# A change to a kernel

A Trainium2 kernel in raw Bass. Each change is traced through the code before it is run; then its result is given, and at the end why.

## The inputs

From the reference program:

~~~python
D_MODEL = 1024
BATCH = 1
SEQ = 256
DEPTH = 2
N_MIXERS = 2
N_HEADS = 16
HEAD_DIM = D_MODEL // N_HEADS
D_ATTN = N_HEADS * HEAD_DIM
DILATED_GROUPS = ((128, 1), (512, 4), (2048, 16))
N_GROUPS = len(DILATED_GROUPS)
BLOCK = 128
D_FF = 7 * D_MODEL // 2
N_EXPERTS = 8
TOP_K = 2
RMS_EPS = 1e-6
kernel_name = 'hybrid_dilated_stickbreaking_moe'
_drawn_inputs = setup_inputs
def setup_inputs(seed: int = 0) -> dict:
    key = jax.random.key(seed)
    ks = jax.random.split(key, 14)
    n_a = (DEPTH + 1) // 2
    n_b = DEPTH // 2
    def w(k, shape, fan_in):
        return jax.random.normal(k, shape, jnp.float32) * (fan_in ** -0.5)
    return {
        'x': jax.random.normal(ks[0], (BATCH, SEQ, D_MODEL), jnp.float32),
        'mix_norm': 1.0 + 0.02 * jax.random.normal(ks[1], (DEPTH, D_MODEL), jnp.float32),
        'ffn_norm': 1.0 + 0.02 * jax.random.normal(ks[2], (DEPTH, D_MODEL), jnp.float32),
        'dil_w_in': w(ks[3], (n_a, D_MODEL, N_GROUPS * 3 * D_ATTN), D_MODEL),
        'dil_w_out': w(ks[4], (n_a, D_ATTN, D_MODEL), D_ATTN),
        'sb_w_qkv': w(ks[5], (n_b, D_MODEL, 3 * D_ATTN), D_MODEL),
        'sb_w_out': w(ks[6], (n_b, D_ATTN, D_MODEL), D_ATTN),
        'ffn_w_gate_up': w(ks[7], (n_a, D_MODEL, 2 * D_FF), D_MODEL),
        'ffn_w_down': w(ks[8], (n_a, D_FF, D_MODEL), D_FF),
        'moe_w_router': w(ks[9], (n_b, D_MODEL, N_EXPERTS), D_MODEL),
        'moe_w_gate_up': w(ks[10], (n_b, N_EXPERTS, D_MODEL, 2 * D_FF), D_MODEL),
        'moe_w_down': w(ks[11], (n_b, N_EXPERTS, D_FF, D_MODEL), D_FF),
        'final_norm': 1.0 + 0.02 * jax.random.normal(ks[12], (D_MODEL,), jnp.float32),
    }
def setup_inputs(seed=0):
    import zlib
    import numpy as np
    out = dict(_drawn_inputs(seed))
    spreads = {}
    factors = {}
    for name, (base, spread) in spreads.items():
        noise = np.random.default_rng([zlib.crc32(name.encode()), seed]).standard_normal(out[name].shape)
        drawn = base * np.exp(spread * noise) if base else spread * noise
        out[name] = __import__('jax').numpy.asarray(drawn.astype(out[name].dtype))
    for name, factor in factors.items():
        out[name] = (out[name] * factor).astype(out[name].dtype)
    return out
~~~

## The kernel

This version passes the check below. Parts that the changes do not touch are left out, as marked.

~~~python
import numpy as np
import concourse.bass as bass
from concourse import mybir
from concourse.alu_op_type import AluOpType as ALU
from contextlib import ExitStack
F32 = mybir.dt.float32
F32R = mybir.dt.float32r
I32 = mybir.dt.int32
ACT = mybir.ActivationFunctionType
AX = mybir.AxisListType
P = 128
T = 256
TT = T // P
D = 1024
KT = D // P
H, DH = 16, 64
G = 3
FF = 3584
NE = 8
QUARTERS, QH = 4, 4
QN = QH * DH
SEEN = 3 * P
EPS = 1e-6
MASKED = 1e30
SK, SN = 4, 512
RAW, SPLIT = 6, 3
GU_CHUNKS = FF // 256
DOWN_GROUPS = FF // (SK * P)
DIL_UNITS = 3 * G
SB_UNITS = 3
OUT_SLABS = 4
FFN_SLABS = 2 * GU_CHUNKS + 2 * DOWN_GROUPS
DENSE_SLABS = QUARTERS * (DIL_UNITS + SB_UNITS) + 2 * OUT_SLABS + FFN_SLABS
def adjacent_tile(k):
    return slice((k // SK) * SK * P + k % SK, (k // SK + 1) * SK * P, SK)
def plain_tile(k):
# ... lines 37 to 39 left out
    def __init__(self, sem, start=0):
        self.sem, self.n, self.turn, self.per = sem, start, None, 0
    def step(self, by=1):
        self.n += by
        return by
# ... lines 45 to 56 left out
class Slabs:
    def __init__(self):
        self.s = 0
    def next(self):
        s, self.s = self.s, self.s + 1
        return s % RAW, s % SPLIT
def trunk(nc, x, mix_norm, ffn_norm, dil_w_in, dil_w_out, sb_w_qkv, sb_w_out, ffn_w_gate_up, ffn_w_down,
          moe_w_router, moe_w_gate_up, moe_w_down, final_norm, out):
    ctx = ExitStack()
    with ctx:
        at = [nc.sbuf_base + (-nc.sbuf_base) % 64]
        def place(name, shape, dt=F32, offset=None):
            size = int(np.prod(shape[1:])) * 4
            if offset is None:
                offset, at[0] = at[0], at[0] + size + (-size) % 64
            return nc.alloc_sbuf_tensor_at(name, shape, dt, offset=offset)
# ... lines 73 to 77 left out
        x_hi = place("x_hi", [P, KT, T], F32R)
        x_lo_at = at[0]
        x_lo = place("x_lo", [P, KT, T], F32R)
# ... lines 81 to 84 left out
        before = place("before", [P, P])
# ... lines 86 to 89 left out
        rstd = place("rstd", [P, TT])
        mean = place("mean", [P, TT])
        guess = place("guess", [P, TT], I32)
        newton = place("newton", [P, TT])
        region = at[0]
        a_qT = place("a_qT", [P, 2, G, 2 * T])
        a_kT = place("a_kT", [P, 2, G, 2 * T])
        a_v = place("a_v", [P, 2, G, TT * QN])
        a_s = place("a_s", [P, 2, G, SEEN])
        a_pT = place("a_pT", [P, 2, SEEN])
# ... lines 100 to 115 left out
        y_hi = place("y_hi", [P, KT, T], F32R)
        y_lo = place("y_lo", [P, KT, T], F32R)
        b_l = place("b_l", [P, 2, 3 * P])
        b_sp = place("b_sp", [P, 2, 3 * P])
        b_z = place("b_z", [P, 2, 3 * P])
# ... lines 121 to 131 left out
        yg = place("yg", [P, D])
        pick = place("pick", [P, TT, P])
# ... lines 134 to 139 stand in the diff
        slot_of = place("slot_of", [P, TT, 2 * NE + 1])
        gate_of = place("gate_of", [P, TT, 2 * NE + 1])
# ... lines 142 to 147 left out
        bank = [ctx.enter_context(nc.psum_tensor(f"bank{b}", [P, 512], F32)) for b in range(8)]
        def sem(name):
            return ctx.enter_context(nc.semaphore(name))
        raw_full = [sem(f"raw_full{i}") for i in range(RAW)]
        s_hi = sem("hi_made")
        s_split = sem("split_made")
        s_free = sem("split_free")
# ... lines 155 to 164 left out
        s_xlo = sem("xlo_made")
        s_qkv = sem("qkv_read")
        s_h = sem("h_made")
        s_scores = sem("scores_made")
        s_scread = sem("scores_read")
# ... lines 170 to 172 left out
        s_pTread = sem("pT_read")
# ... lines 174 to 186 left out
        s_arg = sem("arg_made")
        s_att = sem("att_made")
        s_o = sem("o_made")
# ... lines 190 to 195 stand in the diff
        s_e2 = sem("gate_exp_made")
        s_rank = sem("rank_made")
# ... lines 198 to 234 left out
        def _(sp):
            slabs = Slabs()
            free = Count(s_split)
            def load(src, narrow=False):
                slot, _ = slabs.next()
                free.step()
                sp.wait_ge(s_split, free.now())
                dst = raw[:, slot].rearrange("p k (a n) -> p (k a) n", a=2) if narrow else raw[:, slot]
                sp.dma_start(dst, src).then_inc(raw_full[slot], 16)
# ... lines 244 to 251 stand in the diff
            def load_gate_up(w):
                for j in range(GU_CHUNKS):
# ... lines 254 to 261 left out
            sp.dma_start(h[:, :, :], x[0].rearrange("(t p) d -> p t d", p=P)).then_inc(s_x, 16)
# ... lines 263 to 279 left out
            sp.wait_ge(s_routed, 1)
            turns = sp.value_load(turns_i[0:1, 0:1], min_val=NE, max_val=2 * NE)
            with sp.If(turns > NE):
                with sp.Fori(0, NE) as e:
                    free.enter(e, FFN_SLABS)
                    load_expert(e)
# ... lines 286 to 291 stand in the diff
        @block.gpsimd
        def _(pool):
# ... lines 294 to 361 left out
        def _(act):
            slabs, c = Slabs(), counts_of()
            filled = [Count(s) for s in raw_full]
            done = Count(s_free, SPLIT)
            def hi():
                a, b = slabs.next()
                filled[a].step(16)
                act.wait_ge(raw_full[a], filled[a].now())
                c[s_free].step()
                act.wait_ge(s_free, c[s_free].now())
                nc.scalar.activation(w_hi[:, b], raw[:, a], ACT.Copy).then_inc(s_hi, c[s_hi].step())
            c[s_free].n = 0
            def norm():
                c[s_ssq].step()
                for t in range(TT):
                    ins = nc.scalar.activation(squares[:, t], h[:, t], ACT.Square, accum_out=ssq[:, t:t + 1])
                ins.then_inc(s_ssq, 1)
            def x_hi_parts():
                for b in range(4):
                    c[s_xT].step()
                    act.wait_ge(s_xT, c[s_xT].now())
# ... lines 383 to 401 stand in the diff
                nc.scalar.activation(dst, bank[(done.n - SPLIT - 1) % 2][:, :], ACT.Copy,
                                     scale=scale).then_inc(s_qkv, c[s_qkv].step())
# ... lines 404 to 409 left out
            def keep_transposed(n):
                for g in range(G):
                    m = n * G + g
# ... lines 413 to 419 stand in the diff
                        ahead()
                        g, part = divmod(u, 3)
                        if q >= 2 and u == 0:
                            act.wait_ge(s_pv, (q - 1) * QH * G)
# ... lines 424 to 431 left out
                    elif u // 2 < QH:
                        probabilities(n)
# ... lines 434 to 443 stand in the diff
            x_hi_parts()
            def gate(j):
                done.step(2)
                act.wait_ge(s_free, done.now())
# ... lines 448 to 451 left out
                nc.scalar.activation(f_hi[:, 2 * j:2 * j + 2].rearrange("p a t -> p (a t)"), f_h[:, j % 2],
                                     ACT.Copy).then_inc(s_fhi, 1)
# ... lines 454 to 465 left out
            def log_part(n):
# ... lines 467 to 469 left out
                nc.scalar.activation(b_l[:, n % 2], bank[2 + n % 2][:, 0:SEEN], ACT.Abs).then_inc(s_astep, step.step())
# ... lines 471 to 474 left out
            def head_slot(n):
                if n < H:
                    log_part(n)
                if 0 <= n - 1 < H:
                    m = n - 1
                    act.wait_ge(s_arg, m + 1)
                    if m >= 2:
                        act.wait_ge(s_o, m - 1)
                    nc.scalar.activation(b_att[:, m % 2], b_z[:, m % 2], ACT.Exp).then_inc(s_att, 1)
# ... lines 484 to 490 stand in the diff
                    dst = (b_qT[:, 2 * q:2 * q + 2].rearrange("p b t -> p (b t)"),
                           b_kT[:, 2 * q:2 * q + 2].rearrange("p b t -> p (b t)"), b_v[:, q])[u]
# ... lines 493 to 510 stand in the diff
                for b in range(2):
                    c[s_xg].step()
                    act.wait_ge(s_xg, c[s_xg].now())
                    nc.scalar.activation(
                        g_hi[:, 4 * b:4 * b + 4].rearrange("p k s -> p (k s)"), bank[6 + b][:, :], ACT.Copy).then_inc(s_ghi, c[s_ghi].step())
            tokens_hi()
            with act.Fori(0, turns) as item:
# ... lines 518 to 521 left out
                def silu(j):
                    done.step(2)
                    act.wait_ge(s_free, done.now())
                    act.wait_ge(s_mread, c[s_mread].now(1 if j >= 2 else 0))
                    nc.scalar.activation(m_sg[:, j % 2], bank[j % 2][:, 0:256], ACT.Silu).then_inc(s_msilu, c[s_msilu].step())
                    c[s_mread].step()
                def hidden_hi(j):
                    c[s_mT].step()
                    act.wait_ge(s_mT, c[s_mT].now())
# ... lines 531 to 555 stand in the diff
                for n in range(2):
                    ins = nc.scalar.activation(yg[:, n * SN:(n + 1) * SN], bank[4 + n][:, :], ACT.Copy)
# ... lines 558 to 567 left out
        def _(dve):
            slabs, c = Slabs(), counts_of()
            done = Count(s_free, SPLIT)
            def lo():
                a, b = slabs.next()
                c[s_hi].step()
                dve.wait_ge(s_hi, c[s_hi].now())
                nc.vector.tensor_tensor(w_lo[:, b], raw[:, a], w_hi[:, b].bitcast(F32),
                                                          ALU.subtract).then_inc(s_split, c[s_split].step())
            n_norm = [0]
            steps = Count(s_nstep)
            def inverse_root():
                def link(ins):
                    ins.then_inc(s_nstep, steps.step())
                    dve.wait_ge(s_nstep, steps.now())
                link(nc.vector.tensor_scalar(mean[:, :], ssq[:, :], 1.0 / D, EPS, ALU.mult, ALU.add))
                link(nc.vector.tensor_scalar(guess[:, :], mean[:, :].bitcast(I32), 1, None, ALU.logical_shift_right))
# ... lines 585 to 592 stand in the diff
                n = n_norm[0]
                n_norm[0] += 1
                dve.wait_ge(s_ssq, n + 1)
                inverse_root()
                dve.wait_ge(s_gain[n % 2], 16 * (n // 2 + 1))
                for half in range(2):
                    cols = slice(half * SN, (half + 1) * SN)
                    for t in range(TT):
                        ins = nc.vector.scalar_tensor_tensor(out=hn[:, t, cols], in0=h[:, t, cols],
                                                             scalar=rstd[:, t:t + 1], in1=gains[:, n % 2, cols],
                                                             op0=ALU.mult, op1=ALU.mult)
                    ins.then_inc(s_hn, 1)
            def x_lo_parts():
                for b in range(4):
                    k = slice(2 * b, 2 * b + 2)
                    c[s_xhi].step()
                    dve.wait_ge(s_xhi, c[s_xhi].now())
# ... lines 610 to 634 stand in the diff
                nc.vector.tensor_scalar(m, d_int[:, :], stride - 1, None, ALU.bitwise_and).then_inc(s_dint, 1)
                dve.wait_ge(s_dint, 3 * (g - 1) + 1)
                nc.vector.tensor_scalar(a_s[:, 1, g - 1], m, 0.0, MASKED, ALU.not_equal,
                                        ALU.mult).then_inc(s_dint, 1)
# ... lines 639 to 648 stand in the diff
                    m = n * G + g
                    dve.wait_ge(s_scores, m + 1)
# ... lines 651 to 657 stand in the diff
                    ins = nc.vector.tensor_reduce(nmax[:, n % 2, qt:qt + 1], a_s[:, n % 2, :, cols], AX.XY, ALU.max,
                                                  negate=True)
                ins.then_inc(s_max, 1)
            def finish_head(n):
                dve.wait_ge(s_pv, (n + 1) * G)
                nc.vector.reciprocal(zinv[:, :], zsum[:, n % 2]).then_inc(s_zinv, 1)
                dve.wait_ge(s_zinv, n + 1)
                nc.vector.tensor_tensor(hn[:, :, n * DH:(n + 1) * DH],
                                        bank[7][:, 0:TT * DH].rearrange("p (a d) -> p a d", a=TT),
                                        zinv[:, :].unsqueeze(2).to_broadcast([P, TT, DH]), ALU.mult).then_inc(s_y, 1)
            for q in range(QUARTERS + 1):
                for u in range(DIL_UNITS):
# ... lines 670 to 678 left out
                    elif u // 2 < QH - 1:
                        bias_scores(n + 1)
# ... lines 681 to 693 stand in the diff
                dve.wait_ge(s_silu, j + 1)
                if j >= 2:
                    dve.wait_ge(s_flo, j - 1)
                nc.vector.tensor_tensor(f_h[:, j % 2], f_sg[:, j % 2], bank[4 + 2 * (j % 2) + 1][:, :],
                                        ALU.mult).then_inc(s_gu, 1)
# ... lines 699 to 705 left out
            dve.wait_ge(s_free, done.now())
            for t in range(TT):
                for n in range(2):
                    cols = slice(n * SN, (n + 1) * SN)
                    ins = nc.vector.tensor_tensor(h[:, t, cols], h[:, t, cols], bank[2 * t + n][:, :], ALU.add)
# ... lines 711 to 714 left out
            def head_slot(n):
                if n < H:
                    dve.wait_ge(s_astep, 3 * (n + 1))
                    if n >= 2:
                        dve.wait_ge(s_cum, n - 1)
                    z = bank[2 + n % 2][:, 0:SEEN]
                    nc.vector.scalar_tensor_tensor(out=b_sp[:, n % 2], in0=z, scalar=0.0, in1=b_l[:, n % 2],
                                                   op0=ALU.max, op1=ALU.add).then_inc(s_sp, 1)
                    if n >= 2:
                        dve.wait_ge(s_att, n - 1)
                    nc.vector.tensor_tensor(b_z[:, n % 2], z, hide[:, :], ALU.add).then_inc(s_zread, 1)
                if 0 <= n - 1 < H:
# ... lines 727 to 754 stand in the diff
                ins.then_inc(s_rstep, route.step())
                dve.wait_ge(s_rstep, route.now())
            def over_experts(v):
                return v[:, :].unsqueeze(2).to_broadcast([P, TT, NE])
            def first_of_max(lg, m, cand1, one):
# ... lines 760 to 762 left out
                link(nc.vector.tensor_reduce(small[cand1][:, :], r["cand"][:, :, :], AX.X, ALU.max))
                link(nc.vector.tensor_tensor(r[one][:, :, :], r["rev"][:, :, :], over_experts(small[cand1]),
# ... lines 765 to 771 stand in the diff
            first_of_max("lg2", "m2", "c2", "one2")
            link(nc.vector.tensor_tensor(small["d"][:, :], small["m2"][:, :], small["m1"][:, :], ALU.subtract))
            nc.vector.tensor_tensor(r["took"][:, :, :], r["one1"][:, :, :], r["one2"][:, :, :],
                                    ALU.add).then_inc(s_took, 1)
# ... lines 776 to 780 left out
            link(nc.vector.tensor_tensor(r["tmp"][:, :, :], r["one2"][:, :, :], over_experts(small["w2"]), ALU.mult))
# ... lines 782 to 792 left out
            nc.vector.tensor_scalar(turns_i[:, :], turns_f[:, :], float(NE), None, ALU.add).then_inc(s_routed, 1)
            dve.wait_ge(s_routed, 1)
            turns = dve.value_load(turns_i[0:1, 0:1], min_val=NE, max_val=2 * NE)
# ... lines 796 to 801 left out
            def tokens_lo():
                for b in range(2):
# ... lines 804 to 806 left out
                    nc.vector.tensor_tensor(
                        g_lo[:, k].rearrange("p k s -> p (k s)"), bank[6 + b][:, :],
                        g_hi[:, k].rearrange("p k s -> p (k s)").bitcast(F32), ALU.subtract).then_inc(s_glo, c[s_glo].step())
            def add_expert(t):
                for n in range(2):
                    cols = slice(n * SN, (n + 1) * SN)
                    c[s_scat].step()
                    dve.wait_ge(s_scat, c[s_scat].now())
                    nc.vector.tensor_tensor(h[:, t, cols], h[:, t, cols], bank[6 + n][:, :], ALU.add).then_inc(s_added, c[s_added].step())
# ... lines 816 to 818 left out
            with dve.Fori(0, turns) as item:
                c.enter(ITEM, item)
                def hidden(j):
                    c[s_msilu].step()
                    dve.wait_ge(s_msilu, c[s_msilu].now())
                    dve.wait_ge(s_mT, c[s_mT].now(1 if j >= 2 else 0))
                    nc.vector.tensor_tensor(m_h[:, j % 2], m_sg[:, j % 2], bank[j % 2][:, 256:512],
                                                              ALU.mult).then_inc(s_mread, c[s_mread].step())
                    c[s_mT].step()
                def hidden_lo(j):
                    k = slice(2 * j, 2 * j + 2)
                    c[s_mhi].step()
                    dve.wait_ge(s_mhi, c[s_mhi].now())
                    nc.vector.tensor_tensor(
# ... lines 833 to 849 stand in the diff
                                                          gate_of[:, t, bass.ds(item, 1)], ALU.is_equal, ALU.mult)
# ... lines 851 to 867 stand in the diff
            add_expert(0)
            add_expert(1)
            norm()
        @block.tensor
        def _(pe):
            slabs, c = Slabs(), counts_of()
            split = Count(s_split, RAW)
            def matmul(*a, **k):
                return nc.tensor.matmul(*a, **k)
            def next_slab():
                _, b = slabs.next()
                c[s_split].step()
                pe.wait_ge(s_split, c[s_split].now())
                return b
            def three(dst, left, right, start, stop):
                (lh, ll), (rh, rl) = left, right
                matmul(dst, lh, rh, start=start, stop=False)
                matmul(dst, ll, rh, start=False, stop=False)
                return matmul(dst, lh, rl, start=False, stop=stop)
            def wait_tile(k):
                if k % 2 == 0 and new_x[0]:
                    c[s_xlo].step()
                    pe.wait_ge(s_xlo, c[s_xlo].now())
                    new_x[0] -= 1
            new_x = [0]
            def unit(dst, features):
# ... lines 894 to 896 left out
                for k in range(KT):
                    wait_tile(k)
                    for a in range(2):
                        out_ = dst[:, a * T:(a + 1) * T]
                        cols = slice(a * P, (a + 1) * P)
# ... lines 902 to 904 left out
                        else:
                            (sh, sl), (mh, ml) = (x_hi[:, k, cols], x_lo[:, k, cols]), (hi_[:, k], lo_[:, k])
                        matmul(out_, sh, mh, start=first, stop=False, **two)
# ... lines 908 to 922 stand in the diff
                    for kl in range(SK):
                        k = kh * SK + kl
# ... lines 925 to 933 left out
                    ins.then_inc(s_free, c[s_free].step())
            def transpose_pair(b, dst, cols):
                for kk in range(2):
                    for t in range(TT):
                        ins = nc.tensor.transpose(dst[:, kk * T + t * P:kk * T + (t + 1) * P],
                                                  hn[:, t, cols(2 * b + kk)], ident[:, :])
                ins.then_inc(s_xT, c[s_xT].step())
# ... lines 941 to 947 left out
            nc.tensor.sem_inc(s_free, SPLIT)
            pe.wait_ge(s_const, 2)
            transpose_x(plain_tile)
            tiles = ((slice(0, P), slice(0, P)), (slice(P, T), slice(0, P)), (slice(P, T), slice(P, T)))
            def qk_part(tile, n, g, tok):
# ... lines 953 to 974 stand in the diff
                m, (q, i) = n * G + g, divmod(n, QH)
                pe.wait_ge(s_pTread, m + 1)
                if g == 0 and n >= 1:
                    pe.wait_ge(s_y, n)
                for a, (qt, kt) in enumerate(((0, 0), (1, 0), (1, 1))):
                    v = a_v[:, q % 2, g, kt * QN + i * DH:kt * QN + (i + 1) * DH]
# ... lines 981 to 986 stand in the diff
                        if q * DIL_UNITS + u >= 2:
# ... lines 988 to 990 left out
                    if q == 0:
                        continue
# ... lines 993 to 1027 stand in the diff
                if j >= 2:
                    pe.wait_ge(s_gu, j - 1)
                by_features([bank[4 + 2 * (j % 2) + n] for n in range(2)])
            pe.wait_ge(s_gu, GU_CHUNKS)
            for kg in range(DOWN_GROUPS):
                pe.wait_ge(s_flo, 2 * kg + 2)
                for half in range(2):
                    b = next_slab()
                    for kl in range(SK):
                        k = kg * SK + kl
                        for t in range(TT):
                            tok = slice(t * P, (t + 1) * P)
                            ins = three(bank[2 * t + half][:, :], (f_hi[:, k, tok], f_lo[:, k, tok]),
                                        (w_hi[:, b, kl], w_lo[:, b, kl]), start=k == 0, stop=k == FF // P - 1)
                    ins.then_inc(s_free, c[s_free].step())
# ... lines 1043 to 1046 left out
            def head_slot(n):
                if n < H:
                    if n >= 2:
                        pe.wait_ge(s_zread, n - 1)
                    z = bank[2 + n % 2]
                    matmul(z[:, 0:T], head_part(b_kT, n, slice(0, P)), head_part(b_qT, n, slice(0, T)), start=True,
                           stop=True)
                    matmul(z[:, T:SEEN], head_part(b_kT, n, slice(P, T)), head_part(b_qT, n, slice(P, T)), start=True,
                           stop=True).then_inc(s_z, 1)
# ... lines 1056 to 1074 stand in the diff
                                     stop=kt == 1)
                    ins.then_inc(s_o, 1)
            read = QUARTERS * DIL_UNITS
            for q in range(QUARTERS):
                for u in range(SB_UNITS):
# ... lines 1080 to 1083 left out
                    if m in HEADS_AFTER:
                        pe.wait_ge(s_qkv, read + q * SB_UNITS)
# ... lines 1086 to 1111 stand in the diff
            took = r["took"]
            matmul(bank[5][:, 0:NE], before[:, :], took[:, 0], start=True, stop=True)
# ... lines 1114 to 1116 left out
            matmul(bank[5][:, 2 * NE:3 * NE], ones[:, :], took[:, 1], start=False, stop=True).then_inc(s_rank, 1)
            pe.wait_ge(s_routed, 1)
            turns = pe.value_load(turns_i[0:1, 0:1], min_val=NE, max_val=2 * NE)
# ... lines 1120 to 1211 left out
~~~

## The check

Each version is built for the chip and then run in the instruction-level simulator with its race detector on. The run must end, and the outputs must be finite and agree with the reference within bounds. A version can fail by a data race, a semaphore race, a deadlock, NaN or inf, wrong values, a read of memory that it has not written, or a refusal by the build. The simulator fills memory that was never written with NaN and refuses most reads of bytes that still belong to an earlier tile.

## Change 1, to the kernel above

~~~diff
--- before.py
+++ after.py
@@ -134,6 +134,7 @@
         pick_w = place("pick_w", [P, TT, P])
         put_w = place("put_w", [P, TT * P])
         w_rt = place("w_rt", [P, KT, NE])
+        w_rt2 = place("w_rt2", [P, KT, 2, NE], F32R)
         names = ["lg", "eq", "cand", "one1", "one2", "lg2", "took", "gate", "tmp", "rev", "rank"]
         r = {n: place("r_" + n, [P, TT, NE]) for n in names}
         small = {n: place("r_" + n, [P, TT]) for n in ["m1", "c1", "m2", "c2", "d", "e", "den", "w1", "w2"]}
@@ -190,6 +191,8 @@
         s_ohi = sem("o_hi_made")
         s_olo = sem("o_lo_made")
         s_wrt = sem("router_loaded")
+        s_rthi = sem("router_hi_made")
+        s_rtlo = sem("router_lo_made")
         s_lg = sem("logits_made")
         s_rstep = sem("route_step")
         s_took = sem("took_made")
@@ -244,8 +247,8 @@
             def square(w, kh, cols):
                 return w[kh * SK * P:(kh + 1) * SK * P, cols].rearrange("(k p) n -> p k n", p=P)
             def load_out(w):
-                for ch in range(2):
-                    for kh in range(2):
+                for kh in range(2):
+                    for ch in range(2):
                         load(square(w, kh, slice(ch * SN, (ch + 1) * SN)))
             def load_unit(w, col):
                 load(w[:, col:col + QN].rearrange("(k p) n -> p k n", p=P), True)
@@ -286,6 +289,9 @@
                     free.leave(NE)
             with sp.Else():
                 pass
+            for _ in range(2):
+                slot, _ = slabs.next()
+                sp.sem_inc(raw_full[slot], 16)
             sp.wait_ge(s_hn, 10)
             sp.dma_start(out[0].rearrange("(t p) d -> p t d", p=P), hn[:, :, :]).then_inc(s_out, 16)
             sp.wait_ge(s_out, 16)
@@ -383,19 +389,18 @@
                     nc.scalar.activation(
                         x_hi[:, 2 * b:2 * b + 2].rearrange("p k t -> p (k t)"), bank[b][:, :], ACT.Copy).then_inc(s_xhi, c[s_xhi].step())
             def ahead():
-                if slabs.s < DENSE_SLABS:
-                    hi()
+                hi()
             def y_hi_parts():
                 c[s_xT].step()
                 b = (c[s_xT].n - 1) % 4
                 act.wait_ge(s_xT, c[s_xT].now())
-                nc.scalar.activation(x_hi[:, 2 * b:2 * b + 2].rearrange("p k t -> p (k t)"), bank[(0, 1, 0, 2)[b]][:, :],
+                nc.scalar.activation(x_hi[:, 2 * b:2 * b + 2].rearrange("p k t -> p (k t)"), bank[(4, 6, 4, 2)[b]][:, :],
                                      ACT.Copy).then_inc(s_xhi, c[s_xhi].step())
             act.wait_ge(s_x, 16)
             norm()
             ahead()
+            x_hi_parts()
             ahead()
-            x_hi_parts()
             def keep_unit(dst, scale):
                 done.step()
                 act.wait_ge(s_free, done.now())
@@ -413,7 +418,7 @@
                     act.wait_ge(s_pT, m + 1)
                     if m >= 2:
                         act.wait_ge(s_pv, m - 1)
-                    nc.scalar.activation(a_pT[:, m % 2], bank[5 + m % 2][:, 0:SEEN], ACT.Copy).then_inc(s_pTread, 1)
+                    nc.scalar.activation(a_pT[:, m % 2], bank[5][:, 0:SEEN], ACT.Copy).then_inc(s_pTread, 1)
             for q in range(QUARTERS + 1):
                 for u in range(DIL_UNITS):
                     if q < QUARTERS:
@@ -434,10 +439,11 @@
                     if q == QUARTERS and u in (0, 2):
                         for _ in range(2 if u == 0 else 1):
                             y_hi_parts()
+                    if q == QUARTERS and u in (2, 4):
+                        ahead()
+            y_hi_parts()
             ahead()
-            y_hi_parts()
-            for _ in range(OUT_SLABS - 1):
-                ahead()
+            ahead()
             done.step(OUT_SLABS)
             act.wait_ge(s_h, 2)
             norm()
@@ -484,7 +490,7 @@
                 if n - 2 >= 0 and n % 2 == 1:
                     m = n - 2
                     act.wait_ge(s_o, m + 1)
-                    nc.scalar.activation(y_hi[:, m // 2], bank[6 + m // 2 % 2][:, 0:T], ACT.Copy).then_inc(s_ohi, 1)
+                    nc.scalar.activation(y_hi[:, m // 2], bank[6][:, 0:T], ACT.Copy).then_inc(s_ohi, 1)
             for q in range(QUARTERS):
                 for u in range(SB_UNITS):
                     ahead()
@@ -493,18 +499,21 @@
                     keep_unit(dst, DH ** -0.5 if u == 0 else 1.0)
                     for n in HEADS_AFTER.get(q * SB_UNITS + u, []):
                         head_slot(n)
-            head_slot(12)
+            for n in range(12, H + 2):
+                head_slot(n)
+                if n in (12, 13):
+                    ahead()
             ahead()
-            for n in range(13, H + 2):
-                head_slot(n)
-            for _ in range(OUT_SLABS - 1):
-                ahead()
+            ahead()
             done.step(OUT_SLABS)
             act.wait_ge(s_h, 5)
             norm()
+            act.wait_ge(s_wrt, 16)
+            nc.scalar.activation(w_rt2[:, :, 0], w_rt[:, :, :], ACT.Copy).then_inc(s_rthi, 1)
             x_hi_parts()
             act.wait_ge(s_took, 1)
             nc.scalar.activation(small["e"][:, :], small["d"][:, :], ACT.Exp).then_inc(s_e2, 1)
+            nc.scalar.preload_act_table_set("silu_and_others")
             act.wait_ge(s_routed, 1)
             turns = act.value_load(turns_i[0:1, 0:1], min_val=NE, max_val=2 * NE)
             def tokens_hi():
@@ -531,25 +540,21 @@
                     nc.scalar.activation(m_hi[:, 2 * j:2 * j + 2].rearrange("p a s -> p (a s)"),
                                                          bank[2 + j % 2][:, 0:256], ACT.Copy).then_inc(s_mhi, c[s_mhi].step())
                 for j in range(GU_CHUNKS):
-                    hi()
-                    hi()
+                    ahead()
+                    ahead()
+                    silu(j)
                     if j >= 1:
-                        silu(j - 1)
-                    if j >= 2:
-                        hidden_hi(j - 2)
-                    if j == 6:
+                        hidden_hi(j - 1)
+                    if j == 4:
                         c[s_putT].step()
                         act.wait_ge(s_putT, c[s_putT].now())
                         nc.scalar.activation(put_w[:, :], bank[6][:, 0:T], ACT.Copy).then_inc(s_put, c[s_put].step())
                 for kg in range(DOWN_GROUPS):
-                    hi()
-                    hi()
+                    ahead()
+                    ahead()
                     if kg == 0:
-                        silu(GU_CHUNKS - 1)
-                        hidden_hi(GU_CHUNKS - 2)
-                    if kg == 1:
                         hidden_hi(GU_CHUNKS - 1)
-                    if kg == 4:
+                    if kg == 3:
                         tokens_hi()
                 done.step(2 * DOWN_GROUPS)
                 act.wait_ge(s_free, done.now())
@@ -585,8 +590,11 @@
                 link(nc.vector.tensor_scalar(rstd[:, :].bitcast(I32), guess[:, :], -1.0, float(0x5F3759DF), ALU.mult,
                                              ALU.add))
                 for _ in range(3):
-                    link(nc.vector.tensor_tensor(newton[:, :], rstd[:, :], rstd[:, :], ALU.mult))
-                    link(nc.vector.tensor_tensor(newton[:, :], newton[:, :], mean[:, :], ALU.mult))
+                    for t in range(TT):
+                        ins = nc.vector.scalar_tensor_tensor(
+                            out=newton[:, t:t + 1], in0=rstd[:, t:t + 1], scalar=mean[:, t:t + 1],
+                            in1=rstd[:, t:t + 1], op0=ALU.mult, op1=ALU.mult)
+                    link(ins)
                     link(nc.vector.tensor_scalar(newton[:, :], newton[:, :], -0.5, 1.5, ALU.mult, ALU.add))
                     link(nc.vector.tensor_tensor(rstd[:, :], rstd[:, :], newton[:, :], ALU.mult))
             def norm():
@@ -610,25 +618,29 @@
                     nc.vector.tensor_tensor(x_lo[:, k].rearrange("p k t -> p (k t)"), bank[b][:, :],
                                             x_hi[:, k].rearrange("p k t -> p (k t)").bitcast(F32),
                                             ALU.subtract).then_inc(s_xlo, 1)
-            def add_chunk(ch):
-                done.step(2)
+            def add_chunk(ch, *second):
+                done.step()
                 dve.wait_ge(s_free, done.now())
                 for t in range(TT):
                     cols = slice(ch * SN, (ch + 1) * SN)
-                    ins = nc.vector.tensor_tensor(h[:, t, cols], h[:, t, cols], bank[3 * ch + t][:, :], ALU.add)
+                    ins = nc.vector.tensor_tensor(h[:, t, cols], h[:, t, cols],
+                                                  bank[((0, 1), second)[ch][t]][:, :], ALU.add)
                 ins.then_inc(s_h, 1)
             def ahead():
-                if slabs.s < DENSE_SLABS:
-                    lo()
+                lo()
             def y_lo_parts():
                 c[s_xhi].step()
                 b = (c[s_xhi].n - 1) % 4
                 k = slice(2 * b, 2 * b + 2)
                 dve.wait_ge(s_xhi, c[s_xhi].now())
-                nc.vector.tensor_tensor(x_lo[:, k].rearrange("p k t -> p (k t)"), bank[(0, 1, 0, 2)[b]][:, :],
+                nc.vector.tensor_tensor(x_lo[:, k].rearrange("p k t -> p (k t)"), bank[(4, 6, 4, 2)[b]][:, :],
                                         x_hi[:, k].rearrange("p k t -> p (k t)").bitcast(F32),
                                         ALU.subtract).then_inc(s_xlo, 1)
             nc.vector.sem_inc(s_split, RAW)
+            norm()
+            ahead()
+            x_lo_parts()
+            ahead()
             dve.wait_ge(s_const, 1)
             for g, stride in ((1, 4), (2, 16)):
                 m = a_s[:, 0, g - 1].bitcast(I32)
@@ -639,10 +651,6 @@
                 dve.wait_ge(s_dint, 3 * (g - 1) + 2)
                 nc.vector.tensor_tensor(dist[:, g], a_s[:, 1, g - 1], dist[:, 0],
                                         ALU.add).then_inc(s_dint, 1)
-            norm()
-            ahead()
-            ahead()
-            x_lo_parts()
             dve.wait_ge(s_dmask, 2)
             def bias_scores(n):
                 for g in range(G):
@@ -651,7 +659,7 @@
                     if n >= 2:
                         dve.wait_ge(s_pT, (n - 1) * G)
                     nc.vector.scalar_tensor_tensor(out=a_s[:, n % 2, g], in0=dist[:, g], scalar=negslope[:, n:n + 1],
-                                                   in1=bank[2 + g][:, 0:SEEN], op0=ALU.mult,
+                                                   in1=bank[2 + m % 2][:, 0:SEEN], op0=ALU.mult,
                                                    op1=ALU.add).then_inc(s_scread, 1)
                 dve.wait_ge(s_scread, (n + 1) * G)
                 for qt, cols in enumerate((slice(0, P), slice(P, SEEN))):
@@ -681,13 +689,14 @@
                     if q == QUARTERS and u in (0, 2):
                         for _ in range(2 if u == 0 else 1):
                             y_lo_parts()
+                    if q == QUARTERS and u in (2, 4):
+                        ahead()
+            y_lo_parts()
             ahead()
-            y_lo_parts()
-            for _ in range(OUT_SLABS - 1):
-                ahead()
-            done.step(QUARTERS * DIL_UNITS)
-            for ch in range(2):
-                add_chunk(ch)
+            done.step(QUARTERS * DIL_UNITS + OUT_SLABS - 2)
+            add_chunk(0, 4, 6)
+            ahead()
+            add_chunk(1, 4, 6)
             norm()
             x_lo_parts()
             def gated(j):
@@ -727,28 +736,31 @@
                     m = n - 1
                     dve.wait_ge(s_zread, m + 1)
                     dve.wait_ge(s_cum, m + 1)
-                    nc.vector.tensor_tensor(b_z[:, m % 2], b_z[:, m % 2], bank[4 + m % 2][:, 0:SEEN],
+                    nc.vector.tensor_tensor(b_z[:, m % 2], b_z[:, m % 2], bank[4][:, 0:SEEN],
                                             ALU.subtract).then_inc(s_arg, 1)
                 if n - 2 >= 0 and n % 2 == 1:
                     b = (n - 2) // 2
                     dve.wait_ge(s_ohi, b + 1)
-                    nc.vector.tensor_tensor(y_lo[:, b], bank[6 + b % 2][:, 0:T], y_hi[:, b].bitcast(F32),
+                    nc.vector.tensor_tensor(y_lo[:, b], bank[6][:, 0:T], y_hi[:, b].bitcast(F32),
                                             ALU.subtract).then_inc(s_olo, 1)
             for q in range(QUARTERS):
                 for u in range(SB_UNITS):
                     ahead()
                     for n in HEADS_AFTER.get(q * SB_UNITS + u, []):
                         head_slot(n)
-            head_slot(12)
+            for n in range(12, H + 2):
+                head_slot(n)
+                if n in (12, 13):
+                    ahead()
             ahead()
-            for n in range(13, H + 2):
-                head_slot(n)
-            for _ in range(OUT_SLABS - 1):
-                ahead()
-            done.step(QUARTERS * SB_UNITS)
-            for ch in range(2):
-                add_chunk(ch)
+            done.step(QUARTERS * SB_UNITS + OUT_SLABS - 2)
+            add_chunk(0, 5, 7)
+            ahead()
+            add_chunk(1, 5, 7)
             norm()
+            dve.wait_ge(s_rthi, 1)
+            nc.vector.tensor_tensor(w_rt2[:, :, 1], w_rt[:, :, :], w_rt2[:, :, 0].bitcast(F32),
+                                    ALU.subtract).then_inc(s_rtlo, 1)
             x_lo_parts()
             route = Count(s_rstep)
             def link(ins):
@@ -765,7 +777,9 @@
                                              ALU.is_equal))
             dve.wait_ge(s_clear, 1)
             dve.wait_ge(s_lg, 1)
-            link(nc.vector.tensor_copy(r["lg"][:, :, :].rearrange("p t e -> p (t e)"), bank[4][:, 0:TT * NE]))
+            halves = bank[4][:, 0:2 * TT * NE].rearrange("p (t a e) -> p t a e", t=TT, a=2)
+            link(nc.vector.tensor_copy(r["tmp"][:, :, :], halves[:, :, 1]))
+            link(nc.vector.tensor_tensor(r["lg"][:, :, :], halves[:, :, 0], r["tmp"][:, :, :], ALU.add))
             first_of_max("lg", "m1", "c1", "one1")
             link(nc.vector.scalar_tensor_tensor(out=r["lg2"][:, :, :], in0=r["one1"][:, :, :], scalar=-3e38,
                                                 in1=r["lg"][:, :, :], op0=ALU.mult, op1=ALU.add))
@@ -833,17 +847,16 @@
                         m_lo[:, k].rearrange("p a s -> p (a s)"), bank[2 + j % 2][:, 0:256],
                         m_hi[:, k].rearrange("p a s -> p (a s)").bitcast(F32), ALU.subtract).then_inc(s_mlo, c[s_mlo].step())
                 for j in range(GU_CHUNKS):
-                    lo()
-                    lo()
+                    ahead()
+                    ahead()
+                    hidden(j)
                     if j >= 1:
-                        hidden(j - 1)
-                    if j >= 2:
-                        hidden_lo(j - 2)
+                        hidden_lo(j - 1)
+                    if j == 1:
+                        add_expert(0)
                     if j == 2:
-                        add_expert(0)
+                        add_expert(1)
                     if j == 3:
-                        add_expert(1)
-                    if j == 4:
                         dve.wait_ge(s_putT, c[s_putT].now())
                         for t in range(TT):
                             ins = nc.vector.tensor_scalar(pick_w[:, t], slot_no[:, :], slot_of[:, t, bass.ds(item, 1)],
@@ -851,17 +864,14 @@
                         ins.then_inc(s_pickw, c[s_pickw].step())
                         c[s_putT].step()
                 for kg in range(DOWN_GROUPS):
-                    lo()
-                    lo()
+                    ahead()
+                    ahead()
                     if kg == 0:
-                        hidden(GU_CHUNKS - 1)
-                        hidden_lo(GU_CHUNKS - 2)
+                        hidden_lo(GU_CHUNKS - 1)
                     if kg == 1:
-                        hidden_lo(GU_CHUNKS - 1)
-                    if kg == 2:
                         pick_tokens(item + 1)
                         c[s_xg].step(2)
-                    if kg == 4:
+                    if kg == 3:
                         tokens_lo()
                 c.leave(ITEM, turns, {s_hi, s_split, s_pick, s_xg, s_ghi, s_glo, s_msilu, s_mT, s_mread, s_mhi, s_mlo,
                                       s_scat, s_added, s_putT, s_pickw})
@@ -908,15 +918,21 @@
                         matmul(out_, sl, mh, start=False, stop=False, **two)
                         ins = matmul(out_, sh, ml, start=False, stop=last, **two)
                 ins.then_inc(s_free, c[s_free].step())
-            def out_slab(ch, kh, xh, xl):
-                b = next_slab()
-                for kl in range(SK):
+            held = {}
+            def out_part(ch, kh, part, banks, xh, xl, parts=2):
+                if part == 0:
+                    held[ch] = next_slab()
+                b = held[ch]
+                for kl in range(part * SK // parts, (part + 1) * SK // parts):
                     k = kh * SK + kl
                     for t in range(TT):
                         tok = slice(t * P, (t + 1) * P)
-                        ins = three(bank[3 * ch + t][:, :], (xh[:, k, tok], xl[:, k, tok]),
+                        ins = three(bank[banks[ch][t]][:, :], (xh[:, k, tok], xl[:, k, tok]),
                                     (w_hi[:, b, kl], w_lo[:, b, kl]), start=k == 0, stop=k == KT - 1)
-                ins.then_inc(s_free, c[s_free].step())
+                if part == parts - 1:
+                    ins.then_inc(s_free, c[s_free].step())
+            def out_slab(ch, kh, banks, xh, xl):
+                out_part(ch, kh, 0, banks, xh, xl, parts=1)
             def by_features(banks):
                 for kh in range(2):
                     b = next_slab()
@@ -953,22 +969,23 @@
                 q, i = divmod(n, QH)
                 rows = slice((i % 2) * DH, (i % 2 + 1) * DH)
                 return tile[rows, q % 2, g, (i // 2) * T + tok.start:(i // 2) * T + tok.stop]
-            def scores(n):
-                for g in range(G):
-                    if n >= 1:
-                        pe.wait_ge(s_scread, (n - 1) * G + g + 1)
-                    matmul(bank[2 + g][:, 0:P], qk_part(a_qT, n, g, slice(0, P)), qk_part(a_kT, n, g, slice(0, P)),
-                           start=True, stop=True)
-                    matmul(bank[2 + g][:, P:SEEN], qk_part(a_qT, n, g, slice(P, T)), qk_part(a_kT, n, g, slice(0, T)),
-                           start=True, stop=True).then_inc(s_scores, 1)
+            def scores(n, g):
+                m = n * G + g
+                if m >= 2:
+                    pe.wait_ge(s_scread, m - 1)
+                s_ = bank[2 + m % 2]
+                matmul(s_[:, 0:P], qk_part(a_qT, n, g, slice(0, P)), qk_part(a_kT, n, g, slice(0, P)),
+                       start=True, stop=True)
+                matmul(s_[:, P:SEEN], qk_part(a_qT, n, g, slice(P, T)), qk_part(a_kT, n, g, slice(0, T)),
+                       start=True, stop=True).then_inc(s_scores, 1)
             def transpose_p(n, g):
                 m = n * G + g
                 if g == 0:
                     pe.wait_ge(s_exp, n + 1)
-                if m >= 2:
-                    pe.wait_ge(s_pTread, m - 1)
+                if m >= 1:
+                    pe.wait_ge(s_pTread, m)
                 for a in range(3):
-                    ins = nc.tensor.transpose(bank[5 + m % 2][:, a * P:(a + 1) * P],
+                    ins = nc.tensor.transpose(bank[5][:, a * P:(a + 1) * P],
                                               a_s[:, n % 2, g, a * P:(a + 1) * P], ident[:, :])
                 ins.then_inc(s_pT, 1)
             def weigh_v(n, g):
@@ -981,6 +998,7 @@
                     ins = matmul(bank[7][:, qt * DH:(qt + 1) * DH], a_pT[:, m % 2, a * P:(a + 1) * P], v,
                                  start=g == 0 and a == 0, stop=g == G - 1 and a in (0, 2), skip_group_check=True)
                 ins.then_inc(s_pv, 1)
+            banks = ((0, 1), (4, 6))
             for q in range(QUARTERS + 1):
                 for u in range(DIL_UNITS):
                     if q < QUARTERS:
@@ -993,35 +1011,48 @@
                     n = (q - 1) * QH + u // 2
                     if u == 0:
                         pe.wait_ge(s_qkv, q * DIL_UNITS)
-                        scores(n)
+                        for g in range(G):
+                            scores(n, g)
                         if q == QUARTERS:
                             pe.wait_ge(s_y, 2 * QH)
-                            transpose_pair(0, bank[0], plain_tile)
-                            transpose_pair(1, bank[1], plain_tile)
+                            transpose_pair(0, bank[4], plain_tile)
+                            transpose_pair(1, bank[6], plain_tile)
                     elif u % 2 == 1:
+                        more = u // 2 < QH - 1
                         transpose_p(n, 0)
+                        if more:
+                            scores(n + 1, 0)
                         transpose_p(n, 1)
-                        if u // 2 < QH - 1:
-                            scores(n + 1)
+                        if more:
+                            scores(n + 1, 1)
                         weigh_v(n, 0)
                         transpose_p(n, 2)
+                        if more:
+                            scores(n + 1, 2)
                         weigh_v(n, 1)
                     else:
+                        if q == QUARTERS and u == 8:
+                            out_part(1, 1, 0, banks, x_hi, x_lo)
                         weigh_v(n - 1, 2)
-                        if q == QUARTERS and u == 2:
+                        if q < QUARTERS:
+                            continue
+                        if u == 2:
                             pe.wait_ge(s_y, 3 * QH)
                             pe.wait_ge(s_xlo, 5)
-                            transpose_pair(2, bank[0], plain_tile)
-                        if q == QUARTERS and u == 4:
+                            transpose_pair(2, bank[4], plain_tile)
+                            pe.wait_ge(s_xlo, 6)
+                            out_slab(0, 0, banks, x_hi, x_lo)
+                        if u == 4:
                             pe.wait_ge(s_xlo, 7)
-                            out_slab(0, 0, x_hi, x_lo)
+                            out_slab(1, 0, banks, x_hi, x_lo)
+                        if u == 6:
+                            out_part(0, 1, 0, banks, x_hi, x_lo)
             pe.wait_ge(s_y, H)
             transpose_pair(3, bank[2], plain_tile)
             c[s_xlo].step(4)
             pe.wait_ge(s_xlo, c[s_xlo].now())
-            out_slab(0, 1, x_hi, x_lo)
-            out_slab(1, 0, x_hi, x_lo)
-            out_slab(1, 1, x_hi, x_lo)
+            for ch in range(2):
+                out_part(ch, 1, 1, banks, x_hi, x_lo)
             pe.wait_ge(s_h, 2)
             transpose_x(adjacent_tile)
             for j in range(GU_CHUNKS):
@@ -1056,19 +1087,19 @@
                 if 0 <= n - 1 < H:
                     m = n - 1
                     pe.wait_ge(s_spm, m + 1)
-                    if m >= 2:
-                        pe.wait_ge(s_arg, m - 1)
-                    sums = bank[4 + m % 2]
+                    if m >= 1:
+                        pe.wait_ge(s_arg, m)
+                    sums = bank[4]
                     matmul(sums[:, 0:SEEN], from_on[:, :], b_sp[:, m % 2], start=True, stop=False)
                     matmul(sums[:, P:T], ones[:, :], b_sp[:, m % 2, T:SEEN], start=False, stop=True).then_inc(s_cum, 1)
                 if n - 2 >= 0:
                     m = n - 2
                     pe.wait_ge(s_att, m + 1)
-                    if m >= 4 and m % 2 == 0:
-                        pe.wait_ge(s_olo, m // 2 - 1)
+                    if m >= 2 and m % 2 == 0:
+                        pe.wait_ge(s_olo, m // 2)
                     q, i = divmod(m, QH)
                     rows = slice((m % 2) * DH, (m % 2 + 1) * DH)
-                    o = bank[6 + m // 2 % 2]
+                    o = bank[6]
                     for kt in range(2):
                         v = b_v[:, q, kt * QN + i * DH:kt * QN + (i + 1) * DH]
                         ins = matmul(o[rows, kt * P:T], v, b_att[:, m % 2, kt * T:T + kt * P], start=kt == 0,
@@ -1086,26 +1117,30 @@
                     for n in HEADS_AFTER.get(m, []):
                         head_slot(n)
             pe.wait_ge(s_qkv, read + QUARTERS * SB_UNITS)
-            head_slot(12)
-            pe.wait_ge(s_olo, 4)
-            out_slab(0, 0, y_hi, y_lo)
-            for n in range(13, H + 2):
+            banks = ((0, 1), (5, 7))
+            for n in range(12, H + 2):
                 head_slot(n)
+                if n in (12, 13):
+                    pe.wait_ge(s_olo, 4)
+                    out_slab(n - 12, 0, banks, y_hi, y_lo)
+                if n in (14, 15):
+                    pe.wait_ge(s_olo, 6)
+                    out_part(n - 14, 1, 0, banks, y_hi, y_lo)
             pe.wait_ge(s_olo, H // 2)
-            out_slab(0, 1, y_hi, y_lo)
-            out_slab(1, 0, y_hi, y_lo)
-            out_slab(1, 1, y_hi, y_lo)
+            for ch in range(2):
+                out_part(ch, 1, 1, banks, y_hi, y_lo)
             pe.wait_ge(s_h, 5)
             transpose_x(adjacent_tile)
             new_x[0] = 0
             c[s_xlo].step(4)
             pe.wait_ge(s_xlo, c[s_xlo].now())
-            pe.wait_ge(s_wrt, 16)
+            pe.wait_ge(s_rtlo, 1)
             for t in range(TT):
                 tok = slice(t * P, (t + 1) * P)
                 for k in range(KT):
                     for part, xx in enumerate((x_hi, x_lo)):
-                        ins = matmul(bank[4][:, t * NE:(t + 1) * NE], xx[:, k, tok].bitcast(F32), w_rt[:, k],
+                        ins = matmul(bank[4][:, 2 * t * NE:2 * (t + 1) * NE], xx[:, k, tok],
+                                     w_rt2[:, k].rearrange("p a e -> p (a e)"),
                                      start=k == 0 and part == 0, stop=k == KT - 1 and part == 1)
             ins.then_inc(s_lg, 1)
             pe.wait_ge(s_took, 1)
~~~

### Trace

1. Hunks in diff order.
 - `w_rt2` [P, 8, 2, 8] F32R adds 512 bytes per partition. `s_rthi`/`s_rtlo` are new.
 - `load_out` becomes kh-outer, ch-inner.
 - SP gains two `sp.sem_inc(raw_full[slot], 16)`.
 - ACT and DVE `ahead()` lose the `DENSE_SLABS` guard. The y parts move to banks 4, 6, 4, 2.
 - `a_pT` reads bank 5 only. Output blocks use bank 6 only, cumulative sums bank 4 only, scores banks 2 and 3.
 - The Newton step uses a per-column `scalar_tensor_tensor`.
 - `add_chunk` banks become (0,1) with (4,6) or (5,7). `out_part` splits a slab.
 - Router logits become 16 columns per token tile in bank 4. A Silu table preload is added.
 - The expert loop pulls silu, hidden, pick and token steps earlier.

2. Slab arithmetic. FFN_SLABS = 28 + 14 = 42. DENSE_SLABS = 4*(9+3) + 8 + 42 = 98. ACT's `ahead` calls are 2 + 36 + 2 + 2 = 42 through the first output projection (40 slabs consumed). The dense FFN adds 42, the second mixer 12 and its tail 4, giving 100. ACT and DVE therefore enter the item loop two slabs ahead. Each trip converts 42, so the last trip converts two slabs that do not exist. 98 % 6 = 2 and 42 % 6 = 0, so SP's phantom slots are 2 and 3. ACT's last two in a trip are traced indices 140 and 141, also slots 2 and 3. The numbers match.

3. First output projection. SP's order is (kh0,ch0), (kh0,ch1), (kh1,ch0), (kh1,ch1). PE takes slabs at u=2 `out_slab(0, 0`, u=4 `out_slab(1, 0`, u=6 `out_part(0, 1, 0`, u=8 `out_part(1, 1, 0`: the same order. ACT converts 38 at u=2 (needs slab 35 freed) and 39 at u=4 (needs 36, freed at PE's u=2). Later 40 needs 37, and 41 needs 38, freed by the final part. No cycle arises. DVE's `done` is 3 + 38 + 1 = 42 for chunk 0, which is slab 38 freed, the ch0/kh1 slab. Correct.

4. Do y transposes and output groups collide in banks 4 and 6? Part 2 enters bank 4 after `pe.wait_ge(s_xlo, 5)`, DVE's read following ACT's. `out_slab(0, 0` waits for 6, so k 0..3 exist. `out_slab(1, 0` enters banks 4 and 6 after 7, when both are read. The u=6 and u=8 parts use k 4 and 5 from part 2. k 6 and 7 come after the final x_lo wait. Closed.

5. Scores in two banks: `if m >= 2: pe.wait_ge(s_scread, m - 1)` covers the read of m-2. For head n+1, g=2, it needs the bias of (n+1, 0), whose score is already issued; DVE's own wait is on transposes of head n-1. Transposes in bank 5 wait for `s_pTread` m. ACT's copy of m=3n+2 waits for `s_pv` 3n+1, and `weigh_v(n, 0)` precedes `transpose_p(n, 2)`. No cycle.

6. Second mixer. Sums m waits for `s_arg` m, which DVE makes in slot m, while PE is in slot m+1. The output of even m waits for `s_olo` m/2, made in DVE slot m+1, before PE slot m+2. At n=12 `s_olo` 4 covers y k 0..3; at 14, 6 covers k 4 and 5. Banks 0 and 1 are released by the `s_qkv` wait, and 5 and 7 are outside the heads' banks. Closed.

7. Router: ACT writes half 0 after `s_wrt`, DVE half 1 after `s_rthi`, and PE waits for `s_rtlo`. Token tile 1's start clears bits in bank 4, not data, by the Trainium skill's PSUM page; tile 0 is complete by then. `halves` reads one PSUM operand per DVE instruction, and `tmp` is linked before use. Newton's two column writes precede one link on the last. Both hold.

8. Expert loop: silu(j) at trip j waits for slabs 2j and 2j+1; the two conversions before it need slabs up to 2j only. hidden_hi(j-1) follows the transpose of j-1. Part of PE's loop (lines 1120 to 1211) is left out, so its order is not settled here.

9. Do the two added increments order with the loads of the same semaphores? A real load is `free.step()`, `sp.wait_ge(s_split, free.now())`, then `sp.dma_start(dst, src).then_inc(raw_full[slot], 16)`. The addition is only `slot, _ = slabs.next()` and `sp.sem_inc(raw_full[slot], 16)`, with neither step nor wait.

10. Number the final expert's slabs 98 to 139. Slot 2 last loads slab 134, slot 3 slab 135. SP's final load, 139, waits only for slab 133 to be split (RAW = 6). It then falls to the increments. The earlier `s_routed` wait, or the untaken If, holds nothing concerning slab 134.

11. ACT's next use of slot 2 is `act.wait_ge(raw_full[a], filled[a].now())` for slab 134. Let its threshold be V. Completed earlier loads left V-16. Slab 134's DMA adds 16, and so does the `sem_inc`. The DMA is asynchronous. The Trainium skill's DMA page says that two increments in flight on one semaphore can meet a wait before the data has landed, and that the full completion count is what orders. So V can be reached by SP's bare increment alone, with ACT then reading `raw[:, 2]` while the DMA writes it. Slot 3 with slab 135 is the same.

12. Is there an intervening order? Splitting of 133 is in-order before 134 on ACT and DVE, so SP's wait proves 133 only. SP waits on neither slab 134's DMA nor its split before incrementing. `free.leave(NE)` stands inside the If branch; its body is left out, but the branch is not taken when turns = NE. The suspicion stands: two unordered increments can meet one wait.

13. Weighing: the dense rewrites close by their waits. The uncovered point is the pair of `sem_inc` lines. Unordered increments exist on every schedule; a stale read of slot 2 follows only if the DMA is late. The forecast is a semaphore race reported on `raw_full`, with a data race on `raw` as its possible consequence.

Verdict before the run: it fails with a semaphore race (chance of passing: 22 in 100).

### Result

The version failed with a semaphore race.

~~~text
SemaphoreRace: SP (I-1036) increments semaphore 102:raw_full2 from 1152 to 1168 and is not ordered after Activation (I-2385)'s wait for it >= 1152, which can be met by SP (I-634) (incremented it to 1152) and also by this update: on hardware the wait may pass after either.
~~~

## Trying a fix

Step 12 found it: `raw_full2` reaches 1152 by 16 dense and 56 expert loads, I-634 being the last. I-1036's bare increment needs a wait proving that slab split. Steps 9 to 11 supply the ordering; `turns` must set the threshold, because the If is conditional. Slot 3 matches.

~~~diff
--- before.py
+++ after.py
@@ -290,6 +290,7 @@
             with sp.Else():
                 pass
-            for _ in range(2):
+            for i in range(2):
                 slot, _ = slabs.next()
+                sp.wait_ge(s_split, turns * FFN_SLABS + (DENSE_SLABS + 1 + i))
                 sp.sem_inc(raw_full[slot], 16)
             sp.wait_ge(s_hn, 10)
~~~

With `s_split` starting at RAW, the first threshold proves the previous slot 2 slab split, hence ACT's wait passed; the second proves slot 3. Neither threshold needs a phantom slab, and both increments still precede the `s_hn` wait, so no cycle arises. The risks are the register expression in the wait and a fault in the left-out expert loop that the first message hid. The loop's own counts make such an expression likely legal. Chance of passing: 82 in 100.

The patched version passed the check.

The run confirms the order and that `wait_ge` takes the register expression; the patched version was not run on a chip. The patch cures the fault and keeps the whole change. "I-1036's bare increment needs a wait proving that slab split" is too strict: a wait by SP for the completion of that slab's load, on `raw_full2`, would also order the increment. "Steps 9 to 11 supply the ordering" is wrong: they show it missing, and the wait supplies it. The message's 1152 fits eight turns; the sixteen-turn path is not shown tested.

## Why change 1 failed

The deciding rule is the race detector's: an increment that a wait did not count, but by which that wait can also be met, must be ordered after that wait, or after the increments that the wait counted. I-1036 is ordered after neither. Before the change only loads raised `raw_full`, each behind a wait on `s_split` for its slot's previous slab.

A chip can be harmed, depending on timing (not run): ACT could copy `raw[:, 2]` before the data lands. The Trainium skill's DMA page reports stale reads where another increment fills the count.

The trace in hindsight. The forecast before the run was right. Steps 9 to 12 decided it, and they hold: no wait on the added increments, and SP's last load proving only slab 133, in the trace's numbering, split.

Step 2 relies on the dense FFN's conversions and step 8 on the expert loop's PE lines, both left out; step 8 says so. The patched version keeps these rewrites and passes, so the check finds no fault in them together. The second pair, slot 3 with slab 135, is not in the message; the patched version orders it with the `i` = 1 wait.

To carry over. Where a bare increment stands in for a load that never happens, check that it is ordered after the consumer's wait for the last real load on that semaphore, or after that load's own completion. Reuse of the other slots proves neither.
